# A change to a kernel

A Trainium2 kernel in raw Bass. Each change is traced through the code before it is run; then its result is given, and at the end why.

## The inputs

From the reference program:

~~~python
D_MODEL = 1024
BATCH = 1
SEQ = 256
DEPTH = 2
GRID_W = 64
NA_HEADS = 8
NA_HEAD_DIM = 64
NA_WIDTH = NA_HEADS * NA_HEAD_DIM
NA_ROWS = 8
NA_COLS = 16
Q_BLOCK_COLS = 16
KEY_BAND_COLS = Q_BLOCK_COLS + NA_COLS
N_COL_BLOCKS = GRID_W // Q_BLOCK_COLS
F_GROUPS = 4
F_GROUP_DIM = 128
F_WIDTH = F_GROUPS * F_GROUP_DIM
IN_COLS = 3 * NA_WIDTH + F_WIDTH + 2 * D_MODEL
D_FF = 2816
RMS_EPS = 1e-6
D_MIX = D_MODEL
N_MIXERS = 4
D_GROUP = D_MIX // N_MIXERS
MLA_HEADS = 4
MLA_Q_RANK = D_MODEL // 4
MLA_KV_RANK = D_MODEL // 8
MLA_NOPE = 64
MLA_ROPE = 32
MLA_V = D_GROUP // MLA_HEADS
ROPE_THETA = 10000.0
CONV_WIDTH = 3
CONV_CH = D_GROUP
POOL_WINDOWS = (2, 4, 8, 16)
POOL_GROUPS = len(POOL_WINDOWS)
POOL_CH = D_GROUP // POOL_GROUPS
SWA_HEADS = 4
SWA_KV_HEADS = 2
SWA_HEAD_DIM = D_GROUP // SWA_HEADS
SWA_WINDOW = 128
BLOCK = 128
D_FF_2 = -(-8 * D_MODEL // (3 * 256)) * 256
D_IN = sum(IN_SPLITS)
_drawn_inputs = setup_inputs
def setup_inputs(seed=0):
    out = dict(first_inputs(seed))
    for name, value in second_inputs(seed + 1).items():
        if name != "x":
            out[name + "_2"] = value
    return out
def setup_inputs(seed=0):
    import zlib
    import numpy as np
    out = dict(_drawn_inputs(seed))
    spreads = {}
    factors = {}
    for name, (base, spread) in spreads.items():
        noise = np.random.default_rng([zlib.crc32(name.encode()), seed]).standard_normal(out[name].shape)
        drawn = base * np.exp(spread * noise) if base else spread * noise
        out[name] = __import__('jax').numpy.asarray(drawn.astype(out[name].dtype))
    for name, factor in factors.items():
        out[name] = (out[name] * factor).astype(out[name].dtype)
    return out
~~~

## The kernel

This version passes the check below. Parts that the changes do not touch are left out, as marked.

~~~python
from contextlib import ExitStack
import numpy as np
import concourse.bass as bass
from concourse import mybir
F32 = mybir.dt.float32
F32R = mybir.dt.float32r
ACT = mybir.ActivationFunctionType
ALU = mybir.AluOpType
AX = mybir.AxisListType
P = 128
D = 1024
T = 256
TT = T // P
# ... lines 14 to 20 left out
BANK = 512
UNIT = 4 * BANK
SLOTS = 3
GRID_W, NA_H, NA_D, NA_COLS = 64, 8, 64, 16
# ... lines 25 to 29 left out
FG, FC = 4, 128
A_IN = 4096
MLA_H, NOPE, ROPE, MLA_V = 4, 64, 32, 64
MLA_D = NOPE + ROPE
QR, KVR = 256, 128
C_COLS = QR + KVR + ROPE
SW_H, SW_KV, SW_D = 4, 2, 64
WINDOWS = (2, 4, 8, 16)
PC = 64
CONV_W = 3
GD = 256
B_IN = 1952
# ... lines 42 to 57 left out
    norm = 1.0 / np.sqrt(T * FC)
    for odd in range(2):
        angle = 2 * np.pi * np.outer(np.arange(P), np.arange(odd, T, 2)) / T
        at = CA_DFT_T + odd * T
# ... lines 62 to 91 left out
        at = CB_POOL + g * 3 * P
# ... lines 93 to 98 left out
class Signals:
    def __init__(self, sem):
        self.consts_a_landed = sem("consts_a_landed")
        self.consts_b_landed = sem("consts_b_landed")
# ... lines 103 to 113 left out
        self.w_hi_ready = sem("w_hi_ready")
        self.w_lo_ready = sem("w_lo_ready")
        self.unit_done = sem("unit_done")
        self.x_written0 = sem("x_written0")
        self.x_written1 = sem("x_written1")
        self.sq_ready = sem("sq_ready")
        self.ms_ready = sem("ms_ready")
        self.rstd_ready = sem("rstd_ready")
        self.rnext_ready = sem("rnext_ready")
# ... lines 123 to 163 left out
        self.mix_f_ready = sem("mix_f_ready")
# ... lines 165 to 170 stand in the diff
        self.cn_ready = sem("cn_ready")
# ... lines 172 to 226 left out
def build(nc, a, out):
    with ExitStack() as ctx:
        def sb(name, shape, dt=F32):
            return ctx.enter_context(nc.sbuf_tensor(name, shape, dt))
        def psum(name):
            return ctx.enter_context(nc.psum_tensor(name, [P, BANK], F32))
        s = Signals(lambda name: ctx.enter_context(nc.semaphore(name)))
        raw_landed = [ctx.enter_context(nc.semaphore(f"raw_landed{i}")) for i in range(SLOTS)]
# ... lines 235 to 240 left out
        xn = sb("xn", [P, TT, D])
# ... lines 242 to 249 left out
        neghalf = sb("neghalf", [P, 8])
        eps = sb("eps", [P, 8])
        warm = sb("warm", [P, 1])
        ss = sb("ss", [P, TT])
        ms = sb("ms", [P, TT])
# ... lines 255 to 260 stand in the diff
        consts_b = shared
        work = sb("work", [P, 13 * 1024])
# ... lines 263 to 287 left out
        c_nat = area(2304, TT, C_COLS)
        z = area(2304, TT, GD)
        small = area(3136, QR + KVR + CONV_W * GD + GD + SW_H)
# ... lines 291 to 304 left out
        cTh, cTl = bTh[:, 0:3, :], bTl[:, 0:3, :]
        plT = y[:, :, GD:2 * GD]
        c_ss, c_m, c_r = sb("c_ss", [P, TT, 2]), sb("c_m", [P, TT, 2]), sb("c_r", [P, TT, 2])
# ... lines 308 to 311 left out
        pg = [[psum(f"pg{i}{t}") for t in range(TT)] for i in range(2)]
        acc = [psum(f"acc{i}") for i in range(4)]
# ... lines 314 to 320 left out
        def tok(t):
            return slice(t * P, (t + 1) * P)
        def ffn_stages_a(l):
            return ((A_ROUNDS * l, 2 * l, 3 * l, 4 * l), (A_ROUNDS * l + FFN_ROUNDS + MIXA_ROUNDS, 2 * l + 1, 3 * l + 2, 4 * l + 3))
# ... lines 325 to 330 left out
        pairs_b = ((2, 3), (0, 1))
# ... lines 332 to 337 stand in the diff
        block = ctx.enter_context(nc.Block())
        @block.sync
        def _(sp):
            def dram(t, offset, *dims):
                return bass.AP(tensor=a[t].tensor, offset=offset, ap=[list(d) for d in dims])
            def load(slot, rnd, pieces):
                sp.wait_ge(s.w_lo_ready, unit(slot, rnd) + 1)
# ... lines 345 to 350 stand in the diff
            def broadcast(dst, name, offset, n, sem):
                sp.dma_start(dst, dram(name, offset, (0, P), (1, n))).then_inc(sem, 16)
            def block_units(name, l, pitch, width, col, n, first, rnd):
                for half in range(2):
                    i = first + half
                    at = l * (D * pitch) + half * (4 * P * pitch) + col
                    load(i % SLOTS, rnd + i // SLOTS,
                         [rows(name, at + 2 * u * P * pitch, pitch, i % SLOTS, 2 * u * n, 2, n) for u in range(2)])
# ... lines 359 to 377 left out
            for l in range(DEPTH):
                (r1, _, _, _), (r2, _, _, _) = ffn_stages_a(l)
                def first_gain():
                    broadcast(gain_a[:, :], "ffn1_norm", 0, D, s.gain_a_landed)
                def next_gain():
                    sp.wait_ge(s.xn_ready1, 3)
                    broadcast(gain_a[:, :], "ffn1_norm", D, D, s.gain_a_landed)
                def next_gains():
                    sp.wait_ge(s.xn_ready1, 8 * DEPTH - 1)
                    broadcast(gain_m[:, :], "final_norm", 0, D, s.gain_m_landed)
                    broadcast(gain_a[:, :], "attn_norm_2", 0, D, s.gain_a_landed)
                    sp.dma_start(consts_b[:, 0:CB_COLS], a["consts_b"]).then_inc(s.consts_b_landed, 16)
                def gains():
# ... lines 391 to 397 stand in the diff
                def attention_bias():
                    sp.wait_ge(s.rpb_spread, LOADED * NA_DR)
                    for t in range(TT):
                        for r in range(2):
                            first = GRID_H - 1 - (2 * t + r)
                            src = bass.AP(tensor=spread.tensor,
                                          offset=l * (NA_H * NA_DR * GRID_W) + first * GRID_W,
# ... lines 405 to 411 stand in the diff
                for i, name in ((16, "f_w_out"), (17, "f_w_out"), (18, "na_w_out"), (19, "na_w_out")):
                    n = i % 2
                    load(i % SLOTS, rm + i // SLOTS,
# ... lines 415 to 419 left out
            for l in range(DEPTH):
                rm, _, _ = mixb_stage(l)
                block_units("w_in_2", l, B_IN, 0, 0, C_COLS, 0, rm)
                sp.wait_ge(s.xn_ready1, 8 * DEPTH + 6 * l + 1)
# ... lines 424 to 426 left out
                broadcast(small[:, convw_at:convw_at + CONV_W * GD], "conv_w_2", l * CONV_W * GD, CONV_W * GD, s.small_landed)
                broadcast(small[:, pscale_at:pscale_at + GD], "pool_scale_2", l * GD, GD, s.small_landed)
# ... lines 429 to 439 stand in the diff
                    sp.dma_start(dst, dram("pool_w_2", l * (4 * PC * PC) + g * PC * PC, (PC, PC), (2 * PC * PC, 2), (1, PC)))\
# ... lines 441 to 450 stand in the diff
                    sp.wait_ge(s.xn_ready1, 8 * DEPTH + 3)
                    broadcast(gain_a[:, :], "attn_norm_2", D, D, s.gain_a_landed)
                ffn("w_gate_up_2", "w_down_2", l, rf, ((0, None), (4, next_attn_gain if l == 0 else None)))
            sp.wait_ge(s.xn_ready1, 8 * DEPTH + 6 * DEPTH - 1)
            broadcast(gain_m[:, :], "final_norm_2", 0, D, s.gain_m_landed)
            last_round = B_START + DEPTH * B_ROUNDS - 1
            for slot in range(2):
                sp.wait_ge(s.w_lo_ready, unit(slot, last_round) + 4)
# ... lines 459 to 464 left out
        def _(pool):
# ... lines 466 to 472 left out
            def rsqrt(mean, sums, result, n, ready, ms_sem, out_sem, count):
                pool.wait_ge(ready, count)
                pool.tensor_tensor(sums, mean, eps[:, 0:n], ALU.add).then_inc(ms_sem, 1)
                pool.wait_ge(ms_sem, count)
                pool.tensor_tensor(result, sums, neghalf[:, 0:n], ALU.pow).then_inc(out_sem, 1)
            def norm(n):
                for t in range(TT):
                    rsqrt(ss[:, t:t + 1], ms[:, t:t + 1], rstd[:, t:t + 1], 1, s.sq_ready, s.ms_ready, s.rstd_ready,
                          2 * n + t + 1)
# ... lines 482 to 488 left out
            pool.wait_ge(raw_landed[1], 2 * LOADED)
            spread_table()
# ... lines 491 to 499 stand in the diff
                pool.memset(xn[:, :, :], 0.0).then_inc(s.kd_zeroed, 1)
# ... lines 501 to 503 left out
                pool.tensor_tensor(uf_parts[0], uf[:, 0, :], uf[:, 1, :], ALU.add).then_inc(s.uf_sum, 1)
                norm(3 * l + 2)
            pool.wait_ge(s.gain_m_landed, 16 * (DEPTH + 1))
# ... lines 507 to 527 stand in the diff
                    pool.tensor_tensor(krB[:, t, 0:h], kr[:, h:], rope_table(t, 1)[:, 0:h], ALU.mult)
                    pool.tensor_tensor(krB[:, t, h:], kr[:, 0:h], rope_table(t, 1)[:, h:], ALU.mult).then_inc(s.krot_a, 1)
                    pool.wait_ge(s.krot_a, 2 * l + t + 1)
                    dst = mk[:, t, :].rearrange("p (h c) -> p h c", h=MLA_H)[:, :, NOPE:]
                    pool.tensor_tensor(dst, krA[:, t, :].unsqueeze(1).to_broadcast([P, MLA_H, ROPE]),
                                       krB[:, t, :].unsqueeze(1).to_broadcast([P, MLA_H, ROPE]), ALU.add).then_inc(s.krot_ready, 1)
# ... lines 534 to 546 left out
        def _(act_e):
            act_e.wait_ge(s.half_ready, 1)
            act_e.activation(warm[:, :], neghalf[:, 0:1], ACT.Copy)
            def refill(slot, rnd):
                u = unit(slot, rnd)
                act_e.wait_ge(s.unit_done, u + 1)
                act_e.wait_ge(raw_landed[slot], 32 * (rnd + 1))
                act_e.activation(whi[:, slot, :], raw[:, slot, :], ACT.Copy).then_inc(s.w_hi_ready, 1)
            def squares(n, t):
                act_e.wait_ge(x_written[t], LOADED + 2 * n)
                if t == 1:
                    act_e.wait_ge(s.sq_ready, 2 * n + 1)
                act_e.activation(squared, x[:, t, :], ACT.Square, scale=D ** -0.5,
                                 accum_out=ss[:, t:t + 1]).then_inc(s.sq_ready, 1)
            def transposed_hi(t, o):
                for b in range(2):
# ... lines 563 to 584 stand in the diff
                    act_e.activation(sg[:, t, :], pg[par][t][:, 0:FB], ACT.Silu, scale=rstd[:, t:t + 1]).then_inc(s.silu_ready, 1)
                refill(0, rnd + 1)
                act_e.wait_ge(s.ffn_t0_done, STEPS * f + 1)
                silu(0, 0)
                act_e.wait_ge(s.unit_done, unit(1, rnd) + 4)
# ... lines 590 to 606 left out
            def copy(dst, src, sem, scale=1.0):
                act_e.activation(dst, src, ACT.Copy, scale=scale).then_inc(sem, 1)
            def mixer_a(l):
                rnd, r, o = mixa_stage(l)
                begin(rnd, r, o)
                def refills(*units):
                    for i in units:
                        refill(i % SLOTS, rnd + i // SLOTS)
# ... lines 615 to 672 left out
                transposed_hi(1, o + 1)
# ... lines 674 to 699 stand in the diff
                    act_e.activation(sw_nat[:, t, 0:nq].rearrange("p (b g c) -> p b g c", b=2, g=SW_KV),
                                     pg[1][t][:, 0:nq].rearrange("p (g b c) -> p b g c", g=SW_KV, b=2), ACT.Copy, scale=rstd[:, t:t + 1])
                    copy(sw_nat[:, t, nq:], pg[1][t][:, nq:], s.sw_sb, rstd[:, t:t + 1])
                sw_copy(0)
# ... lines 704 to 719 stand in the diff
                act_e.wait_ge(s.swkT_tr, l + 1)
                act_e.wait_ge(s.skd_zeroed, l + 1)
                for g in range(SW_KV):
                    rows = slice(SW_D * g, SW_D * (g + 1))
# ... lines 724 to 730 stand in the diff
                         pg[0][t][:, GD:].rearrange("p (c g n) -> p c g n", c=2, g=2), s.in_sb, rstd[:, t:t + 1])
                def sw_exp(i):
                    n, keys, h0, t = units_b[i]
                    act_e.wait_ge(s.sw_sinkarg, 3 * l + i + 1)
                    for e in range(n):
                        part = sP[:, e * keys:(e + 1) * keys]
                        last = act_e.activation(part, part, ACT.Exp, bias=s_neg[:, i, e:e + 1],
                                                accum_out=s_sum[:, t, h0 + e:h0 + e + 1])
                    last.then_inc(s.sw_exp, 1)
                    act_e.activation(s_snk[:, i, 0:n], s_arg[:, i, 0:n], ACT.Exp).then_inc(s.sw_sinkexp, 1)
                def mla_exp(i):
                    n, keys, h0, t = units_b[i]
                    act_e.wait_ge(s.mla_negmax, 3 * l + i + 1)
                    for e in range(n):
                        part = mP[:, e * keys:(e + 1) * keys]
                        last = act_e.activation(part, part, ACT.Exp, bias=m_neg[:, i, e:e + 1],
                                                accum_out=m_sum[:, t, h0 + e:h0 + e + 1])
                    last.then_inc(s.mla_exp, 1)
                def sw_probs_T(i):
                    act_e.wait_ge(s.swPT_done, 3 * l + i + 1)
                    copy(sPT, acc[2][:, :], s.swPT_sb)
                def mla_probs_T(i):
# ... lines 753 to 759 stand in the diff
                    if n >= 2:
# ... lines 761 to 763 left out
                    act_e.activation(group_squared[:, n % 2, :], y[:, t, g * GD:(g + 1) * GD], ACT.Square, scale=GD ** -0.5,
                                     accum_out=g_ss[:, pair, at:at + 1]).then_inc(s.gsq_ready, 1)
                def pair_hi(k, t):
                    half = 1 - k
# ... lines 768 to 771 left out
                for t in range(TT):
                    act_e.wait_ge(s.mlaT_tr, 4 * l + 3 + t)
# ... lines 774 to 785 stand in the diff
                act_e.wait_ge(s.pooled_done, l + 1)
                for c in range(2):
                    last = act_e.activation(plT[:, c, :], pg[0][c][:, 0:T], ACT.Copy)
                last.then_inc(s.pooled_sb, 1)
                out_gate_copy(0)
# ... lines 791 to 797 stand in the diff
                group_square(4, 0, 0, s.mla_o_sb, 2 * l + 1)
                pair_hi(0, 0)
                mla_exp(2)
# ... lines 801 to 811 stand in the diff
            for t in range(TT):
                act_e.dma_start(x[:, t, :], bass.AP(tensor=a["x"].tensor, offset=t * P * D, ap=[[D, P], [1, D]])).then_inc(x_written[t], LOADED)
# ... lines 814 to 827 left out
        def _(v):
            def refill(slot, rnd):
                v.wait_ge(s.w_hi_ready, unit(slot, rnd) + 1)
                v.tensor_tensor(wlo[:, slot, :], raw[:, slot, :], f32(whi[:, slot, :]), ALU.subtract).then_inc(s.w_lo_ready, 1)
            def operand(n, t, gain, landed, count, half=None):
                v.wait_ge(landed, count)
                for b in range(2) if half is None else (half,):
                    part = slice(b * BANK, (b + 1) * BANK)
                    v.wait_ge(x_written[t], LOADED + 2 * n - (half == 0))
                    v.tensor_tensor(xn[:, t, part], x[:, t, part], gain[:, part], ALU.mult).then_inc(xn_ready[t], 1)
            def transposed_lo(t, o, halves=(0, 1)):
                for b in halves:
                    v.wait_ge(s.xT_hi_ready, 4 * o + 2 * t + b + 1)
                    part = slice(4 * b, 4 * b + 4)
                    v.tensor_tensor(xTl[:, part, tok(t)], pg[b][t][:, :].rearrange("p (c n) -> p c n", c=4),
                                    f32(xTh[:, part, tok(t)]), ALU.subtract).then_inc(s.xT_lo_ready, 1)
# ... lines 844 to 859 stand in the diff
                v.wait_ge(s.rstd_ready, 2 * n + 2)
            def ffn(rnd, f, n, o, factor, gain=None, next_gain=None):
                begin(rnd, n, o, gain)
                def product(t, par, j):
                    v.wait_ge(s.silu_ready, 2 * STEPS * f + 2 * j + t + 1)
                    v.scalar_tensor_tensor(act[:, t, :], pg[par][t][:, FB:2 * FB], rstd[:, t:t + 1], sg[:, t, :],
                                           ALU.mult, ALU.mult).then_inc(s.act_ready, 1)
# ... lines 867 to 905 left out
            def mixer_a(l, next_gain):
                rnd, r, o = mixa_stage(l)
                begin(rnd, r, o, None)
                def refills(*units):
                    for i in units:
                        refill(i % SLOTS, rnd + i // SLOTS)
                def done(b, i, t):
                    if t == 0:
                        v.wait_ge(s.mixa_t0_done, 14 * l + b + 1)
                    else:
                        v.wait_ge(s.unit_done, unit(0, rnd) + i + 4)
# ... lines 917 to 1014 left out
                done(13, 23, 1)
                residual(1, 1, acc[3], 1.0)
# ... lines 1017 to 1048 stand in the diff
                    cos = rope_table(t, 0).unsqueeze(1).to_broadcast([P, MLA_H, ROPE])
                    sin = rope_table(t, 1).unsqueeze(1)
# ... lines 1051 to 1053 left out
                    v.tensor_tensor(ropeB[:, t, :, h2:], q4[:, :, NOPE:NOPE + h2], sin[:, :, h2:].to_broadcast([P, MLA_H, h2]),
                                    ALU.mult).then_inc(s.rope_a, 1)
# ... lines 1056 to 1081 left out
                def sw_out(t):
                    for i in ((0,), (1, 2))[t]:
                        n, keys, h0, _ = units_b[i]
                        v.wait_ge(s.sw_sinkexp, 3 * l + i + 1)
                        last = v.tensor_tensor(s_den[:, t, h0:h0 + n], s_sum[:, t, h0:h0 + n], s_snk[:, i, 0:n], ALU.add)
# ... lines 1087 to 1091 left out
                    v.tensor_tensor(y[:, t, 3 * GD:].rearrange("p (g b c) -> p b g c", g=SW_KV, b=2),
                                    acc[3][:, 0:GD].rearrange("p (b g c) -> p b g c", g=SW_KV, b=2),
                                    s_inv[:, t, :].rearrange("p (b g) -> p b g", g=SW_KV).unsqueeze(3).to_broadcast([P, 2, SW_KV, SW_D]),
                                    ALU.mult).then_inc(s.sw_o_sb, 1)
                def mla_out(t):
# ... lines 1097 to 1099 left out
                    v.wait_ge(s.mla_o_done, 3 * l + (1, 3)[t])
                    v.tensor_tensor(y[:, t, 0:GD].rearrange("p (h c) -> p h c", h=MLA_H),
# ... lines 1102 to 1108 stand in the diff
                def scale_pair(k, t):
                    v.wait_ge(s.grstd_ready, 2 * l + k + 1)
                    for i, g in enumerate(pairs_b[k]):
                        c = slice(g * GD, (g + 1) * GD)
                        last = v.scalar_tensor_tensor(xn[:, t, c], y[:, t, c], g_r[:, k, 2 * t + i:2 * t + i + 1], gain_m[:, c],
                                                      ALU.mult, ALU.mult)
                    last.then_inc(xn_ready[t], 1)
                def pair_lo(k, t):
                    half = 1 - k
                    part = slice(4 * half, 4 * half + 4)
                    v.wait_ge(s.xT_hi_ready, 4 * (o + 1) + 2 * k + t + 1)
                    v.tensor_tensor(xTl[:, part, tok(t)], pair_bank(k, t)[:, :].rearrange("p (c n) -> p c n", c=4),
                                    f32(xTh[:, part, tok(t)]), ALU.subtract).then_inc(s.xT_lo_ready, 1)
                sw_max(0)
# ... lines 1123 to 1144 stand in the diff
                scale_pair(0, 1)
# ... lines 1146 to 1164 stand in the diff
                            refills(15)
# ... lines 1166 to 1169 left out
            def first_norm_done(t):
                v.wait_ge(s.rstd_ready, 12 + t + 1)
                v.wait_ge(xn_ready[t], 2 * 8 + 3)
                v.scalar_tensor_tensor(x[:, t, :], x[:, t, :], rfin[:, t:t + 1], gain_m[:, :], ALU.mult, ALU.mult)\
                    .then_inc(x_written[t], 2)
# ... lines 1175 to 1195 left out
        def _(pe):
            def product(dst, pairs, first=True, last=True):
                for i, (xh, xl, wh, wl) in enumerate(pairs):
                    pe.matmul(dst, xh, wh, start=first and i == 0, stop=False)
                    pe.matmul(dst, xh, wl, start=False, stop=False)
                    mm = pe.matmul(dst, xl, wh, start=False, stop=last and i == len(pairs) - 1)
                return mm
            def weights(slot, at, n):
                return whi[:, slot, at:at + n], wlo[:, slot, at:at + n]
# ... lines 1205 to 1212 left out
            def split_ready(slot, rnd):
                pe.wait_ge(s.w_lo_ready, unit(slot, rnd) + 4)
# ... lines 1215 to 1223 left out
            def full_block(slots, rnds, n, banks, t0_sem, before=None, amid=None):
                for t in range(TT):
                    for half in range(2):
                        if before and (t, half) in before:
                            before[t, half]()
                        mm = half_block(t, half, slots[half], rnds[half], n, banks[t], (amid or {}).get((t, half)))
                        if t == 1:
                            mm.then_inc(s.unit_done, 1)
                    if t == 0:
                        mm.then_inc(t0_sem, 1)
# ... lines 1234 to 1291 left out
            def mixer_a(l):
                rnd, r, o = mixa_stage(l)
                def slots(i):
                    return ((i % SLOTS, (i + 1) % SLOTS), (rnd + i // SLOTS, rnd + (i + 1) // SLOTS))
# ... lines 1296 to 1332 left out
                    mm.then_inc(s.na_o_done, 1)
# ... lines 1334 to 1340 stand in the diff
                        at = CA_DFT_T + odd * T
                        mm = pe.matmul(acc[1][:, odd * T:(odd + 1) * T], uf_parts[odd][:, g * FC:(g + 1) * FC], consts_a[:, at:at + T],
# ... lines 1343 to 1399 left out
            def mixer_b(l):
                rnd, r, o = mixb_stage(l)
                def slots(i):
                    return ((i % SLOTS, (i + 1) % SLOTS), (rnd + i // SLOTS, rnd + (i + 1) // SLOTS))
                first_block(*slots(0), C_COLS, pg[0], s.mixb_t0_done, o)
                def latents_T():
                    for t in range(TT):
                        pe.wait_ge(s.cn_ready, 2 * l + t + 1)
# ... lines 1408 to 1423 stand in the diff
                    pe.wait_ge(s.knope_sb, 2 * l + 2)
# ... lines 1425 to 1524 left out
                def pool_mix():
                    pe.wait_ge(s.pooled_sb, l + 1)
                    pe.wait_ge(s.pool_w_landed, 32 * l + 32)
                    for t in range(TT):
# ... lines 1529 to 1535 stand in the diff
                        pe.wait_ge(s.z_ready, 2 * l + 1)
# ... lines 1537 to 1540 left out
                    for c in range(4):
                        at = (4 * half + c) * P
                        tr = pe.transpose(pair_bank(k, t)[:, c * P:(c + 1) * P], xn[:, t, at:at + P], ident[:, :])
# ... lines 1544 to 1554 stand in the diff
                        sw_heads_T()
# ... lines 1556 to 1579 left out
                    if i == 7:
# ... lines 1581 to 1592 stand in the diff
                mla_attend(2)
# ... lines 1594 to 1628 left out
~~~

## The check

Each version is built for the chip and then run in the instruction-level simulator with its race detector on. The run must end, and the outputs must be finite and agree with the reference within bounds. A version can fail by a data race, a semaphore race, a deadlock, NaN or inf, wrong values, a read of memory that it has not written, or a refusal by the build. The simulator fills memory that was never written with NaN and refuses most reads of bytes that still belong to an earlier tile. The race detector takes semaphore waits and drains, with what follows from them, as order. Queue order serves between TensorE's matmuls and transposes, except in the row-tile case below; on another engine it does not order a compute instruction's write after an earlier compute instruction's read, whatever the distance. It also counts as data races, when nothing orders them, two engines on one PSUM bank and 32-partition quadrant, reads included; two matmuls from different row tiles of one tiling mode into one bank and quadrant; and two Pool instructions in which different Q7 cores both read or both write the same 16 partitions, the cores being counted from each operand's start partition. A wait on an engine's compute instruction covers its earlier compute instructions. Most reads of SBUF or PSUM bytes last written under another tensor's name are refused, padding included.

## Change 1, to the kernel above

~~~diff
--- before.py
+++ after.py
@@ -165,6 +165,8 @@
         self.mix_na_ready = sem("mix_na_ready")
         self.mixb_t0_done = sem("mixb_t0_done")
         self.c_sb = sem("c_sb")
+        self.c_eps = sem("c_eps")
+        self.pool_mixed = sem("pool_mixed")
         self.c_sq = sem("c_sq")
         self.c_ms = sem("c_ms")
         self.c_rstd = sem("c_rstd")
@@ -255,6 +257,8 @@
         rstd = sb("rstd", [P, TT])
         rfin = sb("rfin", [P, TT])
         rnext = sb("rnext", [P, TT])
+        msfin = sb("msfin", [P, TT])
+        c_e = sb("c_e", [P, TT])
         consts_a = sb("consts_a", [P, CA_COLS])
         shared = sb("shared", [P, TT * NA_H * T])
         bias = shared[:, :].rearrange("p (t h k) -> p t h k", t=TT, h=NA_H)
@@ -332,6 +336,7 @@
         def pair_bank(k, t):
             return ((pg[1][0], acc[1]), (acc[2], pg[1][0]))[k][t]
         out_b = ((pg[0][0], acc[3]), (acc[1], acc[0]))
+        out_units_b = (10, 11, 12, 14)
         units_b = ((4, P, 0, 0), (2, T, 0, 1), (2, T, 2, 1))
         def unit(slot, rnd):
             return SLOTS * rnd + slot
@@ -345,6 +350,9 @@
                 assert len(pieces) == 2
                 for dst, src in pieces:
                     sp.dma_start(dst, src).then_inc(raw_landed[slot], 16)
+            def skip(slot, rnd):
+                sp.wait_ge(s.w_lo_ready, unit(slot, rnd) + 1)
+                sp.sem_inc(raw_landed[slot], 32)
             def rows(name, offset, pitch, slot, at, k, n):
                 dst = raw[:, slot, at:at + k * n].rearrange("p (k n) -> p k n", k=k)
                 return dst, dram(name, offset, (pitch, P), (pitch * P, k), (1, n))
@@ -391,7 +399,8 @@
                     sp.wait_ge(s.xn_ready1, 8 * l + 1)
                     broadcast(gain_m[:, :], "mix_norm", l * D, D, s.gain_m_landed)
                     broadcast(gain_f[:, :], "ffn2_norm", l * D, D, s.gain_f_landed)
-                    sp.dma_start(consts_a[:, :], a["consts_a"]).then_inc(s.consts_a_landed, 16)
+                    if l == 0:
+                        sp.dma_start(consts_a[:, :], a["consts_a"]).then_inc(s.consts_a_landed, 16)
                 def gate_biases():
                     for t in range(TT):
                         broadcast(gate[:, t, :], "mix_gate_bias", l * 2 * D, 2 * D, s.gate_bias_landed)
@@ -405,7 +414,7 @@
                                           ap=[[DEPTH * NA_H * NA_DR * GRID_W, GRID_W], [NA_DR * GRID_W, NA_H], [1, T]])
                             sp.dma_start(bias[GRID_W * r:GRID_W * (r + 1), t, :, :], src).then_inc(s.bias_landed, 16)
                 ffn("ffn1_w_in", "ffn1_w_out", l, r1,
-                    ((0, first_gain if l == 0 else None), (2, gains), (4, gate_biases), (6, attention_bias)))
+                    ((0, first_gain if l == 0 else None), (2, gains), (3, attention_bias), (5, gate_biases)))
                 rm, _, _ = mixa_stage(l)
                 for b, col in enumerate((0, 512, 1024, 1536, 2048, 2560, 3072, 3584)):
                     block_units("mix_w_in", l, A_IN, 0, col, BANK, 2 * b, rm)
@@ -429,11 +438,9 @@
                 broadcast(small[:, sink_at:sink_at + SW_H], "swa_sinks_2", l * SW_H, SW_H, s.small_landed)
                 block_units("w_in_2", l, B_IN, 0, 1440, BANK, 2, rm)
                 nq = MLA_H * MLA_D
-                load(4 % SLOTS, rm + 1, [rows("w_uq_2", l * (QR * nq) + k * P * nq, nq, 1, k * nq, 1, nq) for k in range(2)])
-                load(5 % SLOTS, rm + 1, [rows("w_ukv_2", l * (KVR * BANK) + u * 256, BANK, 2, u * 256, 1, 256) for u in range(2)])
-                block_units("w_in_2", l, B_IN, 0, 928, BANK, 6, rm)
-                sp.wait_ge(s.w_lo_ready, unit(2, rm + 2) + 1)
-                sp.sem_inc(raw_landed[2], 32)
+                load(4 % SLOTS, rm + 1, [rows("w_uq_2", l * (QR * nq), nq, 1, 0, 2, nq), rows("w_ukv_2", l * (KVR * BANK), BANK, 1, 2 * nq, 1, BANK)])
+                block_units("w_in_2", l, B_IN, 0, 928, BANK, 5, rm)
+                skip(7 % SLOTS, rm + 2)
                 sp.wait_ge(s.pool_zeroed, l + 1)
                 for g in range(2):
                     dst = pool_w[g * PC:(g + 1) * PC, :, g * PC:(g + 1) * PC]
@@ -441,10 +448,12 @@
                         .then_inc(s.pool_w_landed, 16)
                 sp.wait_ge(x_written[1], LOADED + 14)
                 broadcast(gain_m[:, :], "mix_norm_2", l * D, D, s.gain_m_landed)
-                block_units("w_in_2", l, B_IN, 0, 416, BANK, 9, rm)
-                for i in range(4):
-                    slot, at = (11 + i) % SLOTS, (2 * l + 1 - i // 2) * (4 * P * D) + (i % 2) * BANK
-                    load(slot, rm + (11 + i) // SLOTS,
+                block_units("w_in_2", l, B_IN, 0, 416, BANK, 8, rm)
+                for i, u in enumerate(out_units_b):
+                    if u == 14:
+                        skip(13 % SLOTS, rm + 4)
+                    slot, at = u % SLOTS, (2 * l + 1 - i // 2) * (4 * P * D) + (i % 2) * BANK
+                    load(slot, rm + u // SLOTS,
                          [rows("w_o_2", at + 2 * u * P * D, D, slot, 2 * u * BANK, 2, BANK) for u in range(2)])
                 rf, _, _, _ = ffn_stage_b(l)
                 def next_attn_gain():
@@ -491,9 +500,12 @@
             for l in range(DEPTH):
                 norm(3 * l)
                 pool.wait_ge(s.bias_landed, 64 * l + 64)
-                pool.wait_ge(s.consts_a_landed, 16 * l + 16)
+                pool.wait_ge(s.consts_a_landed, 16)
+                (r1, _, _, _), _ = ffn_stages_a(l)
                 for t in range(TT):
                     for h in range(NA_H):
+                        if h % 2 == 0:
+                            pool.wait_ge(s.unit_done, unit(0, r1 + 3 + (t * NA_H + h) // 2) + 4)
                         pool.tensor_tensor(bias[:, t, h, :], bias[:, t, h, :], consts_a[:, CA_MASK:], ALU.add).then_inc(s.bias_masked, 1)
                 norm(3 * l + 1)
                 pool.wait_ge(s.tr_done, 4 * (4 * l + 1) + 4)
@@ -507,21 +519,30 @@
             pool.wait_ge(s.gain_a_landed, 16 * (DEPTH + 1))
             pool.tensor_tensor(gain_a[:, :], gain_a[:, :], gain_m[:, :], ALU.mult).then_inc(s.gain_folded, 1)
             for t in range(TT):
-                rsqrt(ss[:, t:t + 1], ms[:, t:t + 1], rfin[:, t:t + 1], 1, s.sq_ready, s.ms_ready, s.rstd_ready, 12 + t + 1)
-            for t in range(TT):
-                rsqrt(ss[:, t:t + 1], ms[:, t:t + 1], rnext[:, t:t + 1], 1, s.sq_ready, s.ms_ready, s.rnext_ready, 14 + t + 1)
-                pool.wait_ge(s.rnext_ready, t + 1)
-                pool.tensor_tensor(rstd[:, t:t + 1], rnext[:, t:t + 1], rfin[:, t:t + 1], ALU.mult).then_inc(s.rstd_ready, 1)
+                rsqrt(ss[:, t:t + 1], msfin[:, t:t + 1], rfin[:, t:t + 1], 1, s.sq_ready, s.ms_ready, s.rstd_ready, 12 + t + 1)
             for l in range(DEPTH):
-                if l:
-                    norm(7 + 2 * l)
+                for t in range(TT):
+                    if l == 0:
+                        rsqrt(ss[:, t:t + 1], ms[:, t:t + 1], rnext[:, t:t + 1], 1, s.sq_ready, s.ms_ready, s.rnext_ready, 14 + t + 1)
+                        pool.wait_ge(s.rnext_ready, t + 1)
+                        pool.tensor_tensor(rstd[:, t:t + 1], rnext[:, t:t + 1], rfin[:, t:t + 1], ALU.mult).then_inc(s.rstd_ready, 1)
+                        pool.tensor_tensor(c_e[:, t:t + 1], ms[:, t:t + 1], msfin[:, t:t + 1], ALU.mult).then_inc(s.c_eps, 1)
+                        pool.wait_ge(s.c_eps, 2 * t + 1)
+                        pool.tensor_tensor(c_e[:, t:t + 1], c_e[:, t:t + 1], eps[:, 0:1], ALU.mult).then_inc(s.c_eps, 1)
+                    else:
+                        rsqrt(ss[:, t:t + 1], ms[:, t:t + 1], rstd[:, t:t + 1], 1, s.sq_ready, s.ms_ready, s.rstd_ready, 2 * (7 + 2 * l) + t + 1)
+                        pool.tensor_tensor(c_e[:, t:t + 1], ms[:, t:t + 1], eps[:, 0:1], ALU.mult).then_inc(s.c_eps, 1)
+                    pool.wait_ge(s.c_sq, 2 * l + t + 1)
+                    pool.wait_ge(s.c_eps, 2 * (t + 1) if l == 0 else 2 * TT + t + 1)
+                    pool.tensor_tensor(c_m[:, t, :], c_ss[:, t, :], c_e[:, t:t + 1].to_broadcast([P, 2]), ALU.add).then_inc(s.c_ms, 1)
+                    pool.wait_ge(s.c_ms, 2 * l + t + 1)
+                    pool.tensor_tensor(c_r[:, t, :], c_m[:, t, :], neghalf[:, 0:2], ALU.pow).then_inc(s.c_rstd, 1)
                 pool.memset(skD, 0.0).then_inc(s.skd_zeroed, 1)
                 pool.memset(pool_w, 0.0)
                 pool.memset(pool_in, 0.0).then_inc(s.pool_zeroed, 1)
-                for t in range(TT):
-                    rsqrt(c_ss[:, t, :], c_m[:, t, :], c_r[:, t, :], 2, s.c_sq, s.c_ms, s.c_rstd, 2 * l + t + 1)
                 pool.wait_ge(s.consts_b_landed, 16)
                 for t in range(TT):
+                    pool.wait_ge(s.c_sb, 2 * l + t + 1)
                     kr = c_nat[:, t, QR + KVR:C_COLS]
                     h = ROPE // 2
                     pool.tensor_tensor(krA[:, t, :], kr, rope_table(t, 0), ALU.mult)
@@ -563,22 +584,14 @@
                     act_e.wait_ge(s.tr_done, 4 * o + 2 * t + b + 1)
                     act_e.activation(xTh[:, 4 * b:4 * b + 4, tok(t)], pg[b][t][:, :].rearrange("p (c n) -> p c n", c=4),
                                      ACT.Copy).then_inc(s.xT_hi_ready, 1)
-            def begin(rnd, n, o, twice=False):
+            def begin(rnd, n, o):
                 refill(1, rnd)
                 transposed_hi(0, o)
                 squares(n, 0)
-                if twice:
-                    squares(n, 1)
-                    refill(2, rnd)
-                    transposed_hi(1, o)
-                    act_e.wait_ge(s.sq_ready, 2 * n + 2)
-                    squares(n + 1, 0)
-                    squares(n + 1, 1)
-                else:
-                    refill(2, rnd)
-                    transposed_hi(1, o)
-                    squares(n, 1)
-                act_e.wait_ge(s.rstd_ready, 2 * n + 2 + 2 * twice)
+                refill(2, rnd)
+                transposed_hi(1, o)
+                squares(n, 1)
+                act_e.wait_ge(s.rstd_ready, 2 * n + 2)
             def ffn(rnd, f, n, o):
                 begin(rnd, n, o)
                 def silu(t, par):
@@ -674,26 +687,39 @@
                 refills(22, 23, 24)
             def mixer_b(l):
                 rnd, r, o = mixb_stage(l)
-                if l == 0:
-                    begin(rnd, r - 1, o, twice=True)
-                else:
-                    begin(rnd, r, o)
                 def refills(*units):
                     for i in units:
                         refill(i % SLOTS, rnd + i // SLOTS)
+                def skip(i):
+                    act_e.wait_ge(s.w_hi_ready, unit(0, rnd) + i)
+                    act_e.sem_inc(s.w_hi_ready, 1)
                 def done(b, i, t):
                     if t == 0:
                         act_e.wait_ge(s.mixb_t0_done, 8 * l + b + 1)
                     else:
                         act_e.wait_ge(s.unit_done, unit(0, rnd) + i + 4)
-                for t in range(TT):
+                def latent_squares(t):
                     done(0, 1, t)
-                    copy(c_nat[:, t, :], pg[0][t][:, 0:C_COLS], s.c_sb, rstd[:, t:t + 1])
-                    act_e.wait_ge(s.c_sb, 2 * l + t + 1)
-                    act_e.activation(xn[:, t, 0:QR], c_nat[:, t, 0:QR], ACT.Square, scale=QR ** -0.5, accum_out=c_ss[:, t, 0:1])
-                    act_e.activation(xn[:, t, QR:QR + KVR], c_nat[:, t, QR:QR + KVR], ACT.Square, scale=KVR ** -0.5,
+                    act_e.activation(xn[:, t, 0:QR], pg[0][t][:, 0:QR], ACT.Square, scale=QR ** -0.5, accum_out=c_ss[:, t, 0:1])
+                    act_e.activation(xn[:, t, QR:QR + KVR], pg[0][t][:, QR:QR + KVR], ACT.Square, scale=KVR ** -0.5,
                                      accum_out=c_ss[:, t, 1:2]).then_inc(s.c_sq, 1)
-                    refills(3 + t)
+                refills(1)
+                transposed_hi(0, o)
+                n = r - 1 if l == 0 else r
+                squares(n, 0)
+                squares(n, 1)
+                transposed_hi(1, o)
+                refills(2)
+                if l == 0:
+                    act_e.wait_ge(s.sq_ready, 2 * n + 2)
+                    squares(r, 0)
+                refills(3)
+                latent_squares(0)
+                latent_squares(1)
+                refills(4)
+                if l == 0:
+                    squares(r, 1)
+                act_e.wait_ge(s.rstd_ready, 2 * r + 2)
                 def sw_copy(t):
                     done(1, 3, t)
                     nq = SW_H * SW_D
@@ -704,16 +730,15 @@
                 for t in range(TT):
                     act_e.wait_ge(s.cT_tr, 2 * l + t + 1)
                     copy(cTh[:, :, tok(t)], acc[t][:, 0:3 * P].rearrange("p (c n) -> p c n", c=3), s.cT_hi)
-                refills(5, 6)
+                refills(5)
                 sw_copy(1)
-                for t in range(TT):
-                    done(3, 5, t)
+                refills(6)
+                for t in range(TT):
+                    done(3, 4, t)
                     heads = acc[2 + t][:, :].rearrange("p (h c) -> p h c", h=MLA_H)
                     act_e.activation(mk[:, t, :].rearrange("p (h c) -> p h c", h=MLA_H)[:, :, 0:NOPE], heads[:, :, 0:NOPE], ACT.Copy)
                     copy(mv[:, t, :].rearrange("p (h c) -> p h c", h=MLA_H), heads[:, :, NOPE:], s.knope_sb)
-                refills(7)
-                act_e.wait_ge(s.w_hi_ready, unit(1, rnd + 2) + 1)
-                act_e.sem_inc(s.w_hi_ready, 1)
+                skip(7)
                 for t in range(TT):
                     act_e.wait_ge(s.swqT_tr, 2 * l + t + 1)
                     copy(sqT[:, :, tok(t)], acc[2 + t][:, 0:T].rearrange("p (h n) -> p h n", h=2), s.swqT_sb)
@@ -724,7 +749,7 @@
                     last = act_e.activation(skD[rows, g, :], pg[1][0][rows, 0:T], ACT.Copy)
                 last.then_inc(s.swkT_sb, 1)
                 def in_copy(t):
-                    done(4, 7, t)
+                    done(4, 6, t)
                     act_e.wait_ge(s.pool_zeroed, l + 1)
                     act_e.activation(conv_u[:, t, :], pg[0][t][:, 0:GD], ACT.Copy, scale=rstd[:, t:t + 1])
                     copy(pool_in[:, t, :, :].rearrange("p c (g n) -> p c g n", g=3)[:, :, 0:3:2, :],
@@ -753,7 +778,7 @@
                     act_e.wait_ge(s.mlaPT_done, 3 * l + i + 1)
                     copy(mPT, acc[2][:, :], s.mlaPT_sb)
                 def out_gate_copy(t):
-                    done(5, 10, t)
+                    done(5, 9, t)
                     copy(out_gate[:, t, :], pg[1][t][:, 0:GD], s.out_gate_sb, rstd[:, t:t + 1])
                 def group_square(n, g, t, ready, count):
                     act_e.wait_ge(ready, count)
@@ -774,12 +799,12 @@
                     copy(mkT[0:MLA_D, :, tok(t)], pg[1][t][0:MLA_D, :].rearrange("p (h n) -> p h n", h=MLA_H), s.mlaT_k_sb)
                 sw_exp(0)
                 sw_probs_T(0)
-                refills(9)
+                refills(8)
                 sw_exp(1)
                 mla_exp(0)
                 in_copy(1)
                 sw_probs_T(1)
-                refills(10)
+                refills(9)
                 sw_exp(2)
                 mla_probs_T(0)
                 mla_exp(1)
@@ -791,7 +816,7 @@
                 sw_probs_T(2)
                 group_square(0, 3, 0, s.sw_o_sb, 2 * l + 1)
                 group_square(1, 3, 1, s.sw_o_sb, 2 * l + 2)
-                refills(11)
+                refills(10)
                 group_square(2, 2, 0, s.pool_sb, l + 1)
                 group_square(3, 2, 1, s.pool_sb, l + 1)
                 mla_probs_T(1)
@@ -801,11 +826,13 @@
                 out_gate_copy(1)
                 mla_probs_T(2)
                 pair_hi(0, 1)
-                refills(12)
+                refills(11)
                 group_square(5, 0, 1, s.mla_o_sb, 2 * l + 2)
                 group_square(6, 1, 0, s.conv_sb, l + 1)
                 group_square(7, 1, 1, s.conv_sb, l + 1)
-                refills(13, 14)
+                refills(12)
+                skip(13)
+                refills(14)
                 pair_hi(1, 0)
                 pair_hi(1, 1)
                 refills(15)
@@ -844,16 +871,13 @@
             def residual(t, n, bank, factor):
                 part = x[:, t, n * BANK:(n + 1) * BANK]
                 v.scalar_tensor_tensor(part, bank[:, :], factor, part, ALU.mult, ALU.add).then_inc(x_written[t], 1)
-            def begin(rnd, n, o, gain, rescale=None):
+            def begin(rnd, n, o, gain):
                 if gain:
                     operand(n, 0, *gain)
                     transposed_lo(0, o)
                     refill(1, rnd)
                     operand(n, 1, *gain)
                     refill(2, rnd)
-                if rescale:
-                    for t in range(TT):
-                        rescale(t)
                 transposed_lo(1, o)
                 if not gain:
                     refill(2, rnd)
@@ -1017,32 +1041,42 @@
                 operand(r + 1, 1, *next_gain, half=1)
             def mixer_b(l, next_gain):
                 rnd, r, o = mixb_stage(l)
-                begin(rnd, r, o, None, rescale=first_norm_done if l == 0 else None)
                 def refills(*units):
                     for i in units:
                         refill(i % SLOTS, rnd + i // SLOTS)
+                def skip(i):
+                    v.wait_ge(s.w_lo_ready, unit(0, rnd) + i + 3)
+                    v.sem_inc(s.w_lo_ready, 1)
                 def done(b, i, t):
                     if t == 0:
                         v.wait_ge(s.mixb_t0_done, 8 * l + b + 1)
                     else:
                         v.wait_ge(s.unit_done, unit(0, rnd) + i + 4)
+                transposed_lo(1, o)
+                if l == 0:
+                    first_norm_done(0)
+                refills(2, 3)
+                if l == 0:
+                    first_norm_done(1)
+                refills(4)
                 v.wait_ge(s.small_landed, 80 * l + 80)
-                v.wait_ge(s.consts_b_landed, 16)
-                refills(3)
                 for t in range(TT):
                     v.wait_ge(s.c_rstd, 2 * l + t + 1)
                     for i, (c0, c1) in enumerate(((0, QR), (QR, QR + KVR))):
-                        last = v.scalar_tensor_tensor(c_nat[:, t, c0:c1], c_nat[:, t, c0:c1], c_r[:, t, i:i + 1], small[:, c0:c1],
+                        last = v.scalar_tensor_tensor(c_nat[:, t, c0:c1], pg[0][t][:, c0:c1], c_r[:, t, i:i + 1], small[:, c0:c1],
                                                       ALU.mult, ALU.mult)
                     last.then_inc(s.cn_ready, 1)
-                refills(4)
+                for t in range(TT):
+                    v.wait_ge(s.rstd_ready, 2 * r + t + 1)
+                    v.tensor_scalar(c_nat[:, t, QR + KVR:C_COLS], pg[0][t][:, QR + KVR:C_COLS], rstd[:, t:t + 1], None, ALU.mult)                        .then_inc(s.c_sb, 1)
                 for t in range(TT):
                     v.wait_ge(s.cT_hi, 2 * l + t + 1)
                     v.tensor_tensor(cTl[:, :, tok(t)], acc[t][:, 0:3 * P].rearrange("p (c n) -> p c n", c=3),
                                     f32(cTh[:, :, tok(t)]), ALU.subtract).then_inc(s.cT_lo, 1)
-                refills(5, 6, 7)
-                for t in range(TT):
-                    done(2, 4, t)
+                refills(5, 6)
+                v.wait_ge(s.consts_b_landed, 16)
+                for t in range(TT):
+                    v.wait_ge(s.mixb_t0_done, 8 * l + 3 + t)
                     h2 = ROPE // 2
                     q4 = acc[t][:, 0:MLA_H * MLA_D].rearrange("p (h c) -> p h c", h=MLA_H)
                     dst = mq[:, t, :].rearrange("p (h c) -> p h c", h=MLA_H)
@@ -1102,7 +1136,7 @@
                                     pg[0][1][:, 0:GD].rearrange("p (h c) -> p h c", h=MLA_H),
                                     m_inv[:, t, :].unsqueeze(2).to_broadcast([P, MLA_H, MLA_V]), ALU.mult).then_inc(s.mla_o_sb, 1)
                 def conv_in(t):
-                    done(5, 10, t)
+                    done(5, 9, t)
                     v.wait_ge(s.out_gate_sb, 2 * l + t + 1)
                     v.scalar_tensor_tensor(z[:, t, :], pg[1][t][:, GD:], rstd[:, t:t + 1], conv_u[:, t, :], ALU.mult, ALU.mult)\
                         .then_inc(s.z_ready, 1)
@@ -1123,22 +1157,21 @@
                 for t, bank in ((0, 0), (1, 2)):
                     v.wait_ge(s.mlaT_tr, 4 * l + t + 1)
                     v.tensor_copy(mqT[0:MLA_D, :, tok(t)], acc[bank][0:MLA_D, :].rearrange("p (h n) -> p h n", h=MLA_H)).then_inc(s.mlaT_q_sb, 1)
-                v.wait_ge(s.w_lo_ready, unit(1, rnd + 2) + 4)
-                v.sem_inc(s.w_lo_ready, 1)
+                skip(7)
                 sw_max(1)
                 mla_max(0)
-                refills(9)
+                refills(8)
                 sw_out(0)
                 sw_max(2)
-                refills(10)
+                refills(9)
                 mla_max(1)
                 conv_in(0)
                 mla_out(0)
                 sw_out(1)
-                v.wait_ge(s.unit_done, unit(0, rnd) + 8 + 4)
+                v.wait_ge(s.pool_mixed, l + 1)
                 v.tensor_tensor(y[:, :, 2 * GD:3 * GD], pg[0][0][:, :].rearrange("p (t c) -> p t c", t=TT),
                                 small[:, pscale_at:pscale_at + GD].unsqueeze(1).to_broadcast([P, TT, GD]), ALU.mult).then_inc(s.pool_sb, 1)
-                refills(11)
+                refills(10)
                 v.wait_ge(s.gain_m_landed, 16 * (DEPTH + 1) + 16 * l + 16)
                 scale_pair(0, 0)
                 mla_max(2)
@@ -1146,19 +1179,21 @@
                 pair_lo(0, 0)
                 conv_in(1)
                 pair_lo(0, 1)
-                refills(12)
+                refills(11)
                 mla_out(1)
                 v.wait_ge(s.conv_done, l + 1)
                 v.tensor_tensor(y[:, :, GD:2 * GD], pg[1][1][:, :].rearrange("p (t c) -> p t c", t=TT), out_gate[:, :, :],
                                 ALU.mult).then_inc(s.conv_sb, 1)
                 scale_pair(1, 0)
                 scale_pair(1, 1)
-                refills(13, 14)
+                refills(12)
+                skip(13)
+                refills(14)
                 pair_lo(1, 0)
                 pair_lo(1, 1)
                 for n in range(2):
                     for t in range(TT):
-                        done(6 + n, 13 + n, t)
+                        done(6 + n, (12, 14)[n], t)
                         residual(t, n, out_b[n][t], 1.0)
                         operand(r + 1, t, *next_gain, half=n)
                         if t == 0 and n == 0:
@@ -1334,7 +1369,7 @@
                 def dft_positions(g):
                     if g == 0:
                         pe.wait_ge(s.uf_sum, l + 1)
-                        pe.wait_ge(s.consts_a_landed, 16 * l + 16)
+                        pe.wait_ge(s.consts_a_landed, 16)
                     else:
                         pe.wait_ge(s.fT_lo, 4 * l + g)
                     for odd in range(2):
@@ -1408,16 +1443,16 @@
                         for c in range(3):
                             tr = pe.transpose(acc[t][:, c * P:(c + 1) * P], c_nat[:, t, c * P:(c + 1) * P], ident[:, :])
                         tr.then_inc(s.cT_tr, 1)
-                full_block(*slots(2), BANK, pg[1], s.mixb_t0_done, {(1, 0): latents_T})
+                full_block(*slots(2), BANK, pg[1], s.mixb_t0_done, {(1, 1 - l): latents_T})
                 pe.wait_ge(s.cT_lo, 2 * l + 2)
                 split_ready(1, rnd + 1)
                 nq = MLA_H * MLA_D
                 for t in range(TT):
                     mm = product(acc[t][:, 0:nq], [(cTh[:, k, tok(t)], cTl[:, k, tok(t)], *weights(1, k * nq, nq)) for k in range(2)])
-                    mm.then_inc(s.mixb_t0_done if t == 0 else s.unit_done, 1)
-                split_ready(2, rnd + 1)
-                for t in range(TT):
-                    mm = product(acc[2 + t][:, :], [(cTh[:, 2, tok(t)], cTl[:, 2, tok(t)], *weights(2, 0, BANK))])
+                    if t == 0:
+                        mm.then_inc(s.mixb_t0_done, 1)
+                for t in range(TT):
+                    mm = product(acc[2 + t][:, :], [(cTh[:, 2, tok(t)], cTl[:, 2, tok(t)], *weights(1, 2 * nq, BANK))])
                     mm.then_inc(s.mixb_t0_done if t == 0 else s.unit_done, 1)
                 def sw_operands():
                     pe.wait_ge(s.sw_sb, 2 * l + 2)
@@ -1529,7 +1564,7 @@
                         for c in range(2):
                             mm = pe.matmul(pg[0][0][:, t * GD + c * P:t * GD + (c + 1) * P], plT[:, c, tok(t)], pool_w[:, c, :],
                                            start=True, stop=True)
-                    mm.then_inc(s.unit_done, 1)
+                    mm.then_inc(s.pool_mixed, 1)
                 def pair_T(k, t):
                     half = 1 - k
                     if k == 0 and t == 0:
@@ -1544,11 +1579,11 @@
                     tr.then_inc(s.tr_done, 1)
                 for i in range(8):
                     b, t, half = i // 4, (i // 2) % 2, i % 2
-                    u = (6, 9)[b] + half
+                    u = (5, 8)[b] + half
                     mm = half_block(t, half, u % SLOTS, rnd + u // SLOTS, BANK, pg[b][t],
                                     {0: sw_operands, 7: lambda: pair_T(0, 0)}.get(i))
                     if t == 1:
-                        mm.then_inc(s.unit_done, 1)
+                        mm.then_inc(s.unit_done, 2 if u == 6 else 1)
                     elif half == 1:
                         mm.then_inc(s.mixb_t0_done, 1)
                     if i == 0:
@@ -1581,12 +1616,12 @@
                         mla_attend(1)
                         mla_probs_T(2)
                 def project(i, t, amid=None):
-                    k, n, u = i // 2, i % 2, 11 + i
+                    k, n, u = i // 2, i % 2, out_units_b[i]
                     if n == 0:
                         pe.wait_ge(s.xT_lo_ready, 4 * (o + 1) + 2 * k + t + 1)
                     mm = half_block(t, 1 - k, u % SLOTS, rnd + u // SLOTS, BANK, out_b[n][t], amid, first=1)
                     if t == 1:
-                        mm.then_inc(s.unit_done, 1)
+                        mm.then_inc(s.unit_done, 2 if u == 12 else 1)
                     elif k == 1:
                         mm.then_inc(s.mixb_t0_done, 1)
                 project(0, 0, lambda: pair_T(0, 1))
~~~

### Trace

1. Hunks in order.
- Signals: adds `c_eps`, `pool_mixed`. SBUF: adds `msfin`, `c_e`, two [P,2] fp32 tensors. Adds `out_units_b = (10,11,12,14)`.
- SP: `skip` helper; `consts_a` loaded only at l=0; attention bias at step 3, gate biases at 5; w_uq and w_ukv share unit 4; input blocks become units 5,6 and 8,9; units 7 and 13 are skipped.
- Pool: mask adds wait on `unit_done`; `c_r` comes from unscaled latents with `c_e`; zeroing comes later; `kr` waits on `c_sb`.
- ACT: `begin` loses `twice`; mixer_b gets its own opening; latent squares read `pg[0][t]`; refills are renumbered.
- DVE: mixer_b opening, `c_nat` from PSUM, renumbering, `pool_mixed`.
- PE: `consts_a` wait of 16, `latents_T` place `1 - l`, both latent products from slot 1, increments of 2 on units 6 and 12.

2. Unit accounting, relative to the layer's first unit. `done` for t=1 waits `i + 4`, so unit i finished means `unit_done` of i+4. PE increments: units 0,1,2,3 give 4..7. Unit 4 increments once, at the w_ukv t=1 product: 8. Unit 5: 9. Unit 6 adds 2: 11, so unit 7 counts too. Units 8,9: 12,13. Units 10,11: 14,15. Unit 12 adds 2: 17. Unit 14: 18. The total is 15, as with the old fifteen units. `done(4,6,1)` waits 10 and is met by 11; `done(6,12,1)` waits 16 and is met by 17; `done(7,14,1)` waits 18. All hold.

3. `w_hi_ready`: after unit u it is u+1. ACT `skip(7)` waits 7 and makes 8, and refill 8 makes 9, which DVE waits for as `unit + 1`. `skip(13)` waits 13 and makes 14. `w_lo_ready`: after unit u it is u+4. DVE `skip(7)` waits 10 and makes 11; `skip(13)` waits 16 and makes 17. Each manual increment has its own predecessor waited on, so no two increments compete.

4. `raw_landed[1]`: SP `skip(7 % 3, rm+2)` waits `w_lo_ready` of 8, meaning unit 4 is split and its 32 have landed, then adds 32. The load of unit 10 waits 11, after DVE's skip. Refill 10 wants `32*(rnd+4)`, which needs both. `skip(13 % 3, rm+4)` waits 14, unit 10 split; this matches too. The comprehension's inner `u` does not change the outer `u` in Python.

5. Does unit 4 fit? w_uq fills columns 0..767 (k=2, n=384), w_ukv 768..1279, below 2048. PE reads `weights(1, k * nq, nq)` and `weights(1, 2 * nq, BANK)`, the same places. Refill 10 overwrites slot 1 only after `unit_done` 11, well after unit 4.

6. Latent counters. `mixb_t0_done` takes 8l+3 at w_uq t=0 and 8l+4 at w_ukv t=0. DVE waits `8 * l + 3 + t`: for t=1 value 4, whose matmul follows w_uq t=1; the Trainium skill's TensorE page says matmuls complete in program order, so `acc[1]` is finished.

7. Is the folded epsilon right? Scaling the raw latent by rstd and normalising equals raw / sqrt(mean(raw²) + eps/rstd²). At l=0 rstd is `rnext*rfin`, so 1/rstd² is `ms*msfin`; the code multiplies those and then eps. At l=1 it is `ms*eps`. `ms` and `msfin` contain mean plus eps, as the powers do. The rotary columns take `rstd` separately. The values agree.

8. Pool waits. `c_eps` at l=0: t=0 waits 1 then 2, t=1 waits 3 then 4; at l=1, 5 and 6. `ms_ready` goes 13,14 (`msfin`), 15,16. `rstd_ready`: 13,14 then 15,16; at l=1, 19 and 20. `c_m` is waited before the pow. The rewrite of `ms` by a later norm follows the completed read of it through `c_eps`. Broadcasting `c_e[:, t:t+1]` to [P,2] is legal, all SBUF.

9. Opening at l=0, looking for a cycle. ACT: refill 1, hi(0), squares(6,0), squares(6,1), hi(1), refill 2, then squares(7,0) on `x_written[0]` from `first_norm_done(0)`. DVE reaches that after `transposed_lo(1)`, needing only hi(1) and rstd 13. DVE then splits 2 and 3; ACT refill 3 needs unit 0, and first_block has all of xT by then. `first_norm_done(1)` follows and feeds squares(7,1), which follows refill 4. Pool t=0 needs sq 15 and `c_sq` 1; t=1 needs sq 16. Each dependency points backward. At l=1 the squares need only the previous residuals.

10. `latents_T` at (1,1) for l=0 and (1,0) for l=1: it waits `cn_ready`, which DVE raises after refill 4 (unit 1 done). ACT refill 5 needs unit 2, after `cT_hi`, and nothing in `latents_T` needs refill 5. No cycle.

11. PSUM. ACT squares read `pg[0][t]`; DVE reads it after `c_rstd`, which follows `c_sq`. DVE's last read of it precedes the `cT_lo` instructions, and PE waits `cT_lo` of 2l+2 before anything later writes `pg[0]`. PE meanwhile uses `pg[1]` and `acc`. No two engines meet in one bank.

12. `c_nat` is now written by DVE. Earlier users are ordered through `c_sq` (ACT and PE) and `c_rstd` (Pool). At l=0 squares(7,1) may still write `squared` while DVE writes `c_nat[:, 0]`; the place of `squared` is in lines left out. Pool's rotary reads wait `c_sb`; PE reads columns 0..383 after `cn_ready`.

13. Tail. Refill 14 now needs unit 11, `project(1, 1)`, before `pair_hi(1, 0)`. `project(2, ·)` waits for the second pair, so `project(1, 1)` has to be issued earlier. The call order is partly left out, but unit increments 10,11,12 require ascending t=1 projects. The matmuls of `project(1, 1)` read pair 0 operands, already split. SP's load 14 waits 15, reached by refill 11.

14. Layer A. Pool waits from unit 9 to unit 30 after the ffn's first. With FB 256, 2816 gives 11 steps of 3 units, last unit 32, so 30 is reached inside ffn1. Those matmuls do not wait on `bias_masked` in printed lines. `consts_a` has its own tensor and both printed waits become 16; a further wait would be in lines left out. The bias load at step 3 waits `rpb_spread`, whose Pool work comes before these waits.

15. `pool_mixed` reaches l+1 once per layer and DVE waits that before reading `pg[0][0]`. Increments of 2 exist already on `x_written`. SBUF growth is a few bytes.

16. Weighing: no printed line leads to a failure. The riskiest new access is DVE reading `pg[0][t]` in place of an ACT copy; `pe.wait_ge(s.cT_lo, 2 * l + 2)` closes its reuse and `c_sq` through `c_rstd` its sharing with ACT. The remaining doubt is an overlap of `squared` with `c_nat`, and the tail order of the projects. The forecast is that the version passes.

Verdict before the run: it passes the check (chance of passing: 82 in 100).

### Result

The version passed the check.

## Why change 1 passed

A near version failed with a data race:

~~~text
PsumBankConflict: PSUM bank conflict (core 0): Activation READ(pg00) and the earlier DVE READ(pg00) both use PSUM bank 0, partitions 0-31, and nothing orders them: the earlier instruction is DVE instruction #513 and engine Activation is only synchronized with DVE instructions through #510.
[cut]
~~~

From that version to this one:

~~~diff
--- before.py
+++ after.py
@@ -704,7 +704,4 @@
                     act_e.activation(xn[:, t, QR:QR + KVR], pg[0][t][:, QR:QR + KVR], ACT.Square, scale=KVR ** -0.5,
                                      accum_out=c_ss[:, t, 1:2]).then_inc(s.c_sq, 1)
-                def rotary_key(t):
-                    act_e.wait_ge(s.rstd_ready, 2 * r + t + 1)
-                    copy(c_nat[:, t, QR + KVR:C_COLS], pg[0][t][:, QR + KVR:C_COLS], s.c_sb, rstd[:, t:t + 1])
                 refills(1)
                 transposed_hi(0, o)
@@ -723,6 +720,5 @@
                 if l == 0:
                     squares(r, 1)
-                rotary_key(0)
-                rotary_key(1)
+                act_e.wait_ge(s.rstd_ready, 2 * r + 2)
                 def sw_copy(t):
                     done(1, 3, t)
@@ -1072,4 +1068,7 @@
                     last.then_inc(s.cn_ready, 1)
                 for t in range(TT):
+                    v.wait_ge(s.rstd_ready, 2 * r + t + 1)
+                    v.tensor_scalar(c_nat[:, t, QR + KVR:C_COLS], pg[0][t][:, QR + KVR:C_COLS], rstd[:, t:t + 1], None, ALU.mult)                        .then_inc(s.c_sb, 1)
+                for t in range(TT):
                     v.wait_ge(s.cT_hi, 2 * l + t + 1)
                     v.tensor_tensor(cTl[:, :, tok(t)], acc[t][:, 0:3 * P].rearrange("p (c n) -> p c n", c=3),
@@ -1139,6 +1138,4 @@
                 def conv_in(t):
                     done(5, 9, t)
-                    if t == 0:
-                        v.wait_ge(s.rstd_ready, 2 * r + 2)
                     v.wait_ge(s.out_gate_sb, 2 * l + t + 1)
                     v.scalar_tensor_tensor(z[:, t, :], pg[1][t][:, GD:], rstd[:, t:t + 1], conv_u[:, t, :], ALU.mult, ALU.mult)\
~~~

The weakest place is the reading of the latent banks `pg[0][0]` and `pg[0][1]`, now shared by two engines. ACT squares them in `latent_squares` and raises `c_sq`. Pool waits for that and raises `c_rstd`, and DVE waits on `c_rstd` before it normalises into `c_nat`. ACT's reads are therefore finished before DVE's begin.

The near version broke this by giving ACT a second read. `rotary_key` waited only on `rstd_ready`, a Pool semaphore, while DVE's normalising reads could still be running. The message names an ACT read and DVE #513, both on `pg00`, with ACT synchronised with DVE only through #510. That #513 is a latent normalisation is likely, not printed.

In this version the rotary columns are scaled by `v.tensor_scalar(c_nat[:, t, QR + KVR:C_COLS], pg[0][t][:, QR + KVR:C_COLS], rstd[:, t:t + 1], None, ALU.mult)`, on DVE itself, so ACT has no read of the latents left after its squares; its next printed read of these banks is in `in_copy`, after PE has rewritten them. PE's reuse follows `pe.wait_ge(s.cT_lo, 2 * l + 2)`, which stands after those DVE reads.

The rule comes from the message, the check and the Trainium skill's PSUM page: two engines on one bank and quadrant must be ordered, reads against reads included. The page reports it measured on trn2. No chip run of either version is shown: not run.

The trace in hindsight. The forecast was right, and step 11 decided it: ACT's squares reach DVE through `c_sq` and `c_rstd`, and `cT_lo` guards PE's reuse.

Step 9 is false in two phrases. "needing only hi(1) and rstd 13" leaves out `v.wait_ge(xn_ready[t], 2 * 8 + 3)`, a wait for 19. "the squares need only the previous residuals" leaves out the t=1 wait on `sq_ready` for `2 * n + 1`. Neither changes the result.

Steps 12 (place of `squared`) and 13 (order of the project calls) rested on left-out lines, and step 14 partly did. The pass settles for the simulator that no race or deadlock arises there.

To carry over. When a change lets a second engine read a PSUM bank directly in place of an SBUF copy, list every remaining read of that bank by each engine and find the wait that orders each cross-engine pair, reads against reads included; a wait on a third engine helps only if the reader's completion follows from what that engine had waited for.
